# Tail work of the two output projections and two feed-forwards (post-norm, residual, next norm) interleaved with the matmul stream by column count under a fixed PE order

A Trainium2 kernel in Tile, reviewed for correctness before it was run.

## The reference

~~~python
import jax, jax.numpy as jnp
from jax import lax
import numpy as np
D_MODEL = 1024
BATCH = 1
SEQ = 1024
DEPTH = 2
N_A = DEPTH // 2
N_B = DEPTH - N_A
N_META = 16
A_EXPAND = 128
A_HEADS = D_MODEL // A_EXPAND
A_DV = D_MODEL // A_HEADS
A_CHUNK = 64
B_HEADS = 16
B_HDIM = D_MODEL // B_HEADS
Q_BLOCK = 128
FG_BIAS_INIT = 2.0
D_FF = ((8 * D_MODEL // 3 + 63) // 64) * 64
CONV_W = 3
EPS = 1e-6
kernel_name = "yoco_hgrn2_fox_hybrid"
def rmsnorm(x, g):
    xf = x.astype(jnp.float32)
    y = xf * lax.rsqrt(jnp.mean(xf * xf, axis=-1, keepdims=True) + EPS)
    return (y * g.astype(jnp.float32)).astype(x.dtype)
def causal_dwconv(u, w):
    C = u.shape[-1]
    return lax.conv_general_dilated(
        u, w[:, None, :].astype(u.dtype), window_strides=(1,),
        padding=[(CONV_W - 1, 0)], dimension_numbers=("NWC", "WIO", "NWC"),
        feature_group_count=C)
def conv_ffn(x, w_up, conv_w, w_down):
    u = causal_dwconv(x @ w_up, conv_w)
    gate, val = jnp.split(u, 2, axis=-1)
    return (jax.nn.silu(gate) * val) @ w_down
def gla_chunks(q, k, v, logf, s0):
    b = jnp.cumsum(logf, axis=3)
    b_last = b[..., -1:, :]
    q_in = q * jnp.exp(b)
    k_in = k * jnp.exp(-b)
    k_out = k * jnp.exp(b_last - b)
    C = q.shape[3]
    causal = jnp.tril(jnp.ones((C, C), dtype=bool))
    attn = jnp.where(causal, jnp.einsum("bhnck,bhnsk->bhncs", q_in, k_in), 0.0)
    o_intra = jnp.einsum("bhncs,bhnsv->bhncv", attn, v)
    dS = jnp.einsum("bhnck,bhncv->bhnkv", k_out, v)
    decay = jnp.exp(b_last[..., 0, :])
    def step(S, inp):
        d, ds = inp
        return d[..., :, None] * S + ds, S
    S_fin, S_in = lax.scan(step, s0, (jnp.moveaxis(decay, 2, 0), jnp.moveaxis(dS, 2, 0)))
    S_in = jnp.moveaxis(S_in, 0, 2)
    o_inter = jnp.einsum("bhnck,bhnkv->bhncv", q_in, S_in)
    return o_intra + o_inter, S_fin
def hgrn2_mixer(x, w_in, lb, head_gain, w_out):
    Bsz, T, _ = x.shape
    q, f_pre, i, g = jnp.split(x @ w_in, 4, axis=-1)
    f = lb + (1.0 - lb) * jax.nn.sigmoid(f_pre.astype(jnp.float32))
    logf = jnp.log(f)
    k = 1.0 - f
    def heads(t):
        return t.astype(jnp.float32).reshape(Bsz, T, A_HEADS, -1).transpose(0, 2, 1, 3)
    qh, kh, vh, lh = heads(q), heads(k), heads(i), heads(logf)
    def meta_part(t):
        return t[:, :, :N_META][:, :, None]
    def real_part(t):
        return t[:, :, N_META:].reshape(Bsz, A_HEADS, -1, A_CHUNK, t.shape[-1])
    s0 = jnp.zeros((Bsz, A_HEADS, A_EXPAND, A_DV), jnp.float32)
    o_meta, s_meta = gla_chunks(meta_part(qh), meta_part(kh), meta_part(vh), meta_part(lh), s0)
    o_real, _ = gla_chunks(real_part(qh), real_part(kh), real_part(vh), real_part(lh), s_meta)
    o = jnp.concatenate([o_meta.reshape(Bsz, A_HEADS, N_META, A_DV),
                         o_real.reshape(Bsz, A_HEADS, T - N_META, A_DV)], axis=2)
    o = o.transpose(0, 2, 1, 3)
    o = o * lax.rsqrt(jnp.mean(o * o, axis=-1, keepdims=True) + EPS)
    o = o * head_gain.astype(jnp.float32).reshape(A_HEADS, A_DV)
    o = o.reshape(Bsz, T, D_MODEL).astype(x.dtype) * jax.nn.silu(g)
    return o @ w_out
def shared_kv(h, kv_norm, kv_w, fg_b):
    Bsz, T, _ = h.shape
    proj = rmsnorm(h, kv_norm) @ kv_w
    k = proj[..., :D_MODEL].reshape(Bsz, T, B_HEADS, B_HDIM).transpose(0, 2, 1, 3)
    v = proj[..., D_MODEL:2 * D_MODEL].reshape(Bsz, T, B_HEADS, B_HDIM).transpose(0, 2, 1, 3)
    zf = proj[..., 2 * D_MODEL:].astype(jnp.float32) + fg_b.astype(jnp.float32)
    c = jnp.cumsum(jax.nn.log_sigmoid(zf), axis=1).transpose(0, 2, 1)
    return k, v, c
def fox_mixer(x, w_q, w_out, k, v, c):
    Bsz, T, _ = x.shape
    q = (x @ w_q).reshape(Bsz, T, B_HEADS, B_HDIM).transpose(0, 2, 1, 3)
    scale = 1.0 / np.sqrt(B_HDIM).astype(np.float32)
    bounds = [(0, N_META)] + [(N_META + n * Q_BLOCK, N_META + (n + 1) * Q_BLOCK)
                              for n in range((T - N_META) // Q_BLOCK)]
    outs = []
    for s, e in bounds:
        logits = jnp.einsum("bhqd,bhkd->bhqk", q[:, :, s:e], k[:, :, :e]).astype(jnp.float32) * scale
        logits = logits + (c[:, :, s:e, None] - c[:, :, None, :e])
        mask = jnp.arange(s, e)[:, None] >= jnp.arange(e)[None, :]
        p = jax.nn.softmax(jnp.where(mask, logits, -1e30), axis=-1)
        outs.append(jnp.einsum("bhqk,bhkd->bhqd", p.astype(v.dtype), v[:, :, :e]))
    o = jnp.concatenate(outs, axis=2).transpose(0, 2, 1, 3).reshape(Bsz, T, D_MODEL)
    return o @ w_out
def setup_inputs(seed: int = 0) -> dict:
    key = jax.random.key(seed)
    ks = jax.random.split(key, 16)
    D = D_MODEL
    def nrm(k, shape, scale):
        return jax.random.normal(k, shape, jnp.float32) * scale
    return {
        "x": nrm(ks[0], (BATCH, SEQ, D), 1.0),
        "meta_tokens": nrm(ks[1], (N_META, D), 1.0),
        "norm_gains": 1.0 + nrm(ks[2], (DEPTH, 4, D), 0.05),
        "a_w_in": nrm(ks[3], (N_A, D, 4 * D), D ** -0.5),
        "a_lb_logits": nrm(ks[4], (N_A + 1, D), 0.1),
        "a_head_norm": 1.0 + nrm(ks[5], (N_A, D), 0.05),
        "a_w_out": nrm(ks[6], (N_A, D, D), D ** -0.5),
        "kv_norm": 1.0 + nrm(ks[7], (D,), 0.05),
        "kv_w": nrm(ks[8], (D, 2 * D + B_HEADS), D ** -0.5),
        "fg_b": FG_BIAS_INIT + nrm(ks[9], (B_HEADS,), 0.1),
        "b_w_q": nrm(ks[10], (N_B, D, D), D ** -0.5),
        "b_w_out": nrm(ks[11], (N_B, D, D), D ** -0.5),
        "ffn_w_up": nrm(ks[12], (DEPTH, D, 2 * D_FF), D ** -0.5),
        "ffn_conv": nrm(ks[13], (DEPTH, CONV_W, 2 * D_FF), CONV_W ** -0.5),
        "ffn_w_down": nrm(ks[14], (DEPTH, D_FF, D), D_FF ** -0.5),
    }
def reference(x, meta_tokens, norm_gains, a_w_in, a_lb_logits, a_head_norm, a_w_out,
              kv_norm, kv_w, fg_b, b_w_q, b_w_out, ffn_w_up, ffn_conv, ffn_w_down):
    Bsz = x.shape[0]
    meta = jnp.broadcast_to(meta_tokens[None].astype(x.dtype), (Bsz, N_META, D_MODEL))
    h = jnp.concatenate([meta, x], axis=1)
    lb_all = jnp.cumsum(jax.nn.softmax(a_lb_logits.astype(jnp.float32), axis=0), axis=0)
    k_sh = v_sh = c_sh = None
    for l in range(DEPTH):
        g = norm_gains[l]
        hn = rmsnorm(h, g[0])
        if l < N_A:
            mix = hgrn2_mixer(hn, a_w_in[l], lb_all[l], a_head_norm[l], a_w_out[l])
        else:
            if l == N_A:
                k_sh, v_sh, c_sh = shared_kv(h, kv_norm, kv_w, fg_b)
            j = l - N_A
            mix = fox_mixer(hn, b_w_q[j], b_w_out[j], k_sh, v_sh, c_sh)
        h = h + rmsnorm(mix, g[1])
        ff = conv_ffn(rmsnorm(h, g[2]), ffn_w_up[l], ffn_conv[l], ffn_w_down[l])
        h = h + rmsnorm(ff, g[3])
    return h[:, N_META:]
_drawn_inputs = setup_inputs
def setup_inputs(seed=0):
    import zlib
    import numpy as np
    out = dict(_drawn_inputs(seed))
    spreads = {}
    factors = {}
    for name, (base, spread) in spreads.items():
        noise = np.random.default_rng([zlib.crc32(name.encode()), seed]).standard_normal(out[name].shape)
        drawn = base * np.exp(spread * noise) if base else spread * noise
        out[name] = __import__('jax').numpy.asarray(drawn.astype(out[name].dtype))
    for name, factor in factors.items():
        out[name] = (out[name] * factor).astype(out[name].dtype)
    return out
~~~

## The kernel before

This version passed the check below.

Parts that the change does not touch are left out, as marked.

~~~python
from contextlib import ExitStack
import concourse.bass as bass
import concourse.tile as tile
from concourse import mybir
from concourse.masks import make_identity
from concourse._compat import with_exitstack
F32 = mybir.dt.float32
F32R = mybir.dt.float32r
BF16 = mybir.dt.bfloat16
I8 = mybir.dt.int8
U32 = mybir.dt.uint32
AF = mybir.ActivationFunctionType
ALU = mybir.AluOpType
AX = mybir.AxisListType
PSUM = bass.MemoryType.PSUM
P = 128
D = 1024
KT = D // P
NMETA = 16
SEQ = 1024
T = NMETA + SEQ
HEADS = 8
CH = 64
NPAIR = SEQ // (2 * CH)
DFF = 2752
FT = (DFF + P - 1) // P
EPS = 1e-6
BLK_A = [(0, 356), (356, 342), (698, 342)]
BLK_B = [(14, 342), (356, 342), (698, 342)]
BH = 16
HD = 64
HID = [(j * P, P) for j in range(DFF // P)] + [(DFF // P * P, DFF % P)]
CHUNKS = [[0, 1, FT - 1], [2, 3, 4], *[[j, j + 1, j + 2] for j in range(5, 17, 3)], [17, 18, 19, 20]]
OFF, OFF_W0, OFF_W = 1000, 0, 300
LAG, LAG2 = 1, 1
AHEAD, RUSH, SLACK = 2, 2, 5000
KSLACK, GSLACK, GLEAD, GL0, GL7 = 3000, 10000, 0.75, 0.5, 0.3
QR = 128
SMB = {"u": 2, "y": 2, "sq": 2, "sq2": 1, "acc": 2, "rstd": 1, "res": 2}
PSB = {"pj": 2, "g": 3, "pd": 2, "po": 1}
@with_exitstack
def tile_yoco(ctx: ExitStack, tc: tile.TileContext, hT, gains, lbl, w_in, head_g, w_oa,
              kv_w, fg_b, w_q, w_ob, w_up, convw, w_dn, out):
    nc = tc.nc
    A, V, G, PE = nc.scalar, nc.vector, nc.gpsimd, nc.tensor
    cst = ctx.enter_context(tc.tile_pool(name="cst", bufs=1))
    ar = ctx.enter_context(tc.tile_pool(name="ar", bufs=1))
    sm = ctx.enter_context(tc.tile_pool(name="sm", bufs=1))
    ps = ctx.enter_context(tc.tile_pool(name="ps", bufs=1, space=PSUM))
    cnt = [0]
# ... lines 51 to 53 left out
    def unit(i, name, dt=F32):
        return ar.tile([P, D if i in (30, 31) else T], dt, tag=f"u{i}", name=nm(name))
    def psum(tag):
        return ps.tile([P, 512], F32, tag=tag, name=nm(tag), bufs=PSB[tag])
    def tmp(tag, n, dt=F32):
        return sm.tile([P, 358], dt, tag=tag, name=nm(tag), bufs=SMB[tag])[:, :n]
    def f(ap):
        return ap.bitcast(F32)
    ident = cst.tile([P, P], F32, name="ident")
    make_identity(nc, ident)
    ones = cst.tile([P, P], F32, name="ones")
    V.memset(ones, 1.0 / D)
    eps = cst.tile([P, 1], F32, name="eps")
    V.memset(eps, EPS)
    gsb = cst.tile([P, 9, KT], F32, name="gsb")
    nc.sync.dma_start(gsb, gains)
    cw = cst.tile([P, 2 * FT - 1, 3], F32, name="cw")
    halos = cst.tile([P, 12, 2], F32, name="halos")
# ... lines 72 to 74 left out
    class Weights:
        def __init__(self, raws, slots, offset=OFF):
            self.raws, self.slots, self.r, self.s, self.offset = raws, slots, 0, 0, offset
        def load(self, parts, name):
            raw = unit(self.raws[self.r % len(self.raws)], "raw")
            self.r += 1
            a, b = self.slots[self.s % len(self.slots)]
            self.s += 1
            wh = unit(a, name + "h", F32R)
            wl = unit(b, name + "l", F32R)
            with tc.high_priority(offset=self.offset):
                for dst, src in parts(raw):
                    nc.sync.dma_start(dst, src)
            return raw, wh, wl
        def cols(self, w, c0s, gain=None, name="w"):
            n = P // len(c0s)
            r3 = lambda raw: raw[:, :D].rearrange("p (k c) -> p k c", c=P)
            raw, wh, wl = self.load(
                lambda raw: [(r3(raw)[:, :, i * n:(i + 1) * n], w[:, c0:c0 + n].rearrange("(k p) c -> p k c", p=P))
                             for i, c0 in enumerate(c0s)], name)
            if gain is not None:
                G.tensor_mul(r3(raw), r3(raw), gain.unsqueeze(2).to_broadcast([P, KT, P]))
            with tc.high_priority(offset=self.offset):
                split(wh[:, :D], wl[:, :D], raw[:, :D])
            return lambda kt: (wh[:, kt * P:(kt + 1) * P], wl[:, kt * P:(kt + 1) * P])
        def rows(self, w, r0, n=P, name="w"):
            raw, wh, wl = self.load(lambda raw: [(raw[i:i + n, :D], w[r0:r0 + n, :]) for i in range(0, P, n)], name)
            with tc.high_priority(offset=self.offset):
                A.copy(wh[:, :D], raw[:, :D])
                if n < P:
                    G.memset(wl[n:, :D].bitcast(U32), 0)
                V.tensor_sub(wl[:n, :D], raw[:n, :D], f(wh[:n, :D]))
            return lambda ot: (wh[:, ot * P:(ot + 1) * P], wl[:, ot * P:(ot + 1) * P])
    def mm3s(pt, pairs, sl):
        n = len(pairs)
        for j, ((wh, wl), (xh, xl)) in enumerate(pairs):
            PE.matmul(pt, wh, xh[:, sl], start=(j == 0), stop=False)
            if xl is not None:
                PE.matmul(pt, wh, xl[:, sl], start=False, stop=False)
            PE.matmul(pt, wl, xh[:, sl], start=False, stop=(j == n - 1))
            yield (2 + (xl is not None)) * pt.shape[-1]
    def mm3(pt, pairs, sl):
        for _ in mm3s(pt, pairs, sl):
            pass
    def rstd_of(accs, r=None):
        n = accs[0].shape[-1]
        cs = [slice(c, min(c + QR, n)) for c in range(0, n, QR)]
        pt = psum("pd")
        for j, c in enumerate(cs):
            for i, acc in enumerate(accs):
                PE.matmul(pt[:c.stop - c.start, j:j + 1], acc[:, c], ones[:, :1], start=(i == 0), stop=(i == len(accs) - 1))
        q = sm.tile([P, 4], F32, tag="rq", name=nm("rq"), bufs=2)
        m = cs[-1].stop - cs[-1].start
        k = len(cs) - (m < QR)
        for rows, j in ((QR, slice(0, k)), (m, slice(k, len(cs))))[:1 + (m < QR)]:
            A.activation(q[:rows, j], pt[:rows, j], AF.Sqrt, bias=eps[:rows])
            V.reciprocal(q[:rows, j], q[:rows, j])
        dg = tmp("rstd", n)
        pr = psum("pd")[:, :n]
        for j, c in enumerate(cs):
            m = c.stop - c.start
            V.tensor_scalar(dg[:m, c], ident[:m, :m], q[:m, j:j + 1], float(D), ALU.mult, ALU.mult)
            PE.matmul(pr[:, c], ones[:m], dg[:m, c], start=True, stop=True)
        if r is None:
            return pr
        A.copy(r, pr)
    def sumsq(acc, src, tag="sq", eng=G):
        if acc is None:
            acc = tmp("acc", src.shape[-1])
            A.activation(acc, src, AF.Square)
        else:
            sq = tmp(tag, src.shape[-1])
            A.activation(sq, src, AF.Square)
            eng.tensor_add(acc, acc, sq)
        return acc
    def post(acc, m, sl, gpost, res, keep, pre=None, more=None):
        n = sl.stop - sl.start
        r1 = rstd_of([acc])
        acc = None
        for kt in range(KT):
            mk = m[kt][:, sl]
            if more is None or kt % 4 < 2:
                rs = tmp("res", n)
            elif isinstance(more, int):
                ru = unit(more, "res") if kt % 2 == 0 else ru
                rs = ru[:, (kt % 2) * 350:][:, :n]
            else:
                rs = tmp(more[kt % 2], n)
            nc.sync.dma_start(rs, res[kt][:, sl])
            V.scalar_tensor_tensor(mk, mk, gsb[:, gpost, kt:kt + 1], r1, ALU.mult, ALU.mult)
            V.tensor_add(mk, mk, rs)
            dst = keep(kt, sl)
            nc.sync.dma_start(dst, mk[:, n - dst.shape[-1]:])
            if pre is not None:
                split_gain(pre[1][kt], mk, pre[0], kt, sl)
                acc = sumsq(acc, mk, "sq2")
        yield
        if pre is not None:
            rstd_of([acc], pre[2][:, sl])
    def overlap(blocks, work, done, then=None):
        def row_tiles(b):
            t0, n = blocks[b]
            acc = None
            for i in range(KT):
                acc = work(acc, i, slice(t0, t0 + n))
                yield
            behind.append(done(acc, slice(t0, t0 + n)))
        def some(g, k=99):
            while k and next(g, g) is not g:
                k -= 1
        behind = []
        nb = len(blocks)
        for b in range(nb):
            g = row_tiles(b)
            some(g, LAG)
            if b:
                if b > 1:
                    next(behind[b - 2], None)
                next(behind[b - 1])
            some(g)
        g = then(0) if then else iter(())
        some(g, LAG2)
        next(behind[nb - 1])
        next(behind[nb - 2], None)
        some(g)
        for b in range(1, nb):
            g = then(b) if then else iter(())
            if b == nb - 1:
                next(behind[b], None)
            some(g)
    def weave(a, wa, b, wb, lead):
        ca, cb, live = 0, lead * wb, 3
        while live:
            want_b = live == 2 or live == 3 and cb * wa <= ca * wb
            for is_b in (want_b, not want_b):
                if not live >> is_b & 1:
                    continue
                x = next(b if is_b else a, 0)
                if x == 0:
                    live &= ~(1 << is_b)
                elif x is not None:
                    if is_b:
                        cb += x
                    else:
                        ca += x
                if x is not None:
                    break
            else:
                assert False, "both streams wait"
    def split_gain(x, src, g, kt, sl):
        xh, xl = x[0][:, sl], x[1][:, sl]
        if g is None:
            return split(xh, xl, src)
        g = gsb[:, g, kt:kt + 1]
        A.mul(xh, src, g)
        V.scalar_tensor_tensor(xl, src, g, f(xh), ALU.mult, ALU.subtract)
    h_dram = [nc.dram_tensor(f"h{j}", [KT, P, T], F32, kind="Internal").ap() for j in range(3)]
    o_dram = nc.dram_tensor("ob", [KT, P, T], F32, kind="Internal").ap()
    c_dram = nc.dram_tensor("csum", [BH, T], F32, kind="Internal").ap()
    hn = [(unit(kt, f"hnh{kt}", F32R), unit(8 + kt, f"hnl{kt}", F32R)) for kt in range(KT)]
    x0 = [unit(16 + kt, f"x{kt}") for kt in range(KT)]
    r0 = unit(45, "r0")
    hTv = hT.rearrange("(k p) t -> k p t", p=P)
    W = Weights([30, 31, 36, 37], [(24, 25), (26, 27), (28, 29), (42, 43)], OFF_W0)
    def take(i):
        sl = slice(BLK_A[i][0], BLK_A[i][0] + BLK_A[i][1])
        for kt in range(KT):
            nc.sync.dma_start(x0[kt][:, sl], hTv[kt][:, sl])
            split_gain(hn[kt], x0[kt][:, sl], 0, kt, sl)
    def norm0(i):
        sl = slice(BLK_A[i][0], BLK_A[i][0] + BLK_A[i][1])
        accs = [None, None]
        for kt in range(KT):
            accs[kt % 2] = sumsq(accs[kt % 2], x0[kt][:, sl], eng=V if i == 0 and kt % 2 else G)
        rstd_of(accs, r0[:, sl])
    w0 = [W.cols(w_in, [D])]
    take(0)
    w0.extend(W.cols(w_in, [c * D]) for c in (3, 2, 0))
    hg = cst.tile([P, KT], F32, name="hg")
    nc.sync.dma_start(hg, head_g)
    lb2 = cst.tile([P, 2, KT], F32, name="lb2")
    nc.sync.dma_start(lb2, lbl)
    lmx = cst.tile([P, KT], F32, name="lmx")
    V.tensor_max(lmx, lb2[:, 0], lb2[:, 1])
    for j in range(2):
        V.tensor_sub(lb2[:, j], lb2[:, j], lmx)
    A.activation(lb2, lb2, AF.Exp)
    V.tensor_add(lmx, lb2[:, 0], lb2[:, 1])
    V.reciprocal(lmx, lmx)
    V.tensor_mul(lmx, lb2[:, 0], lmx)
    fa = cst.tile([P, KT], F32, name="fa")
    V.tensor_scalar(fa, lmx, -0.5, 0.5, ALU.mult, ALU.add)
    nfa = cst.tile([P, KT], F32, name="nfa")
    V.tensor_scalar(nfa, fa, -1.0, None, ALU.mult)
    fb = cst.tile([P, KT], F32, name="fb")
# ... lines 270 to 275 left out
    cmask = cst.tile([P, P], I8, name="cmask")
    G.memset(cmask, 1)
    G.affine_select(cmask, cmask, pattern=[[1, P]], compare_op=ALU.is_ge, fill=0, base=0, channel_multiplier=-1)
    V.memset(cmask[0:CH, CH:P], 0)
    at = unit(44, "at")
    G.memset(at, 0.0)
    mt = cst.tile([P, 2, P], F32, name="mt")
    G.memset(mt, 0.0)
    am = cst.tile([P, NMETA], F32, name="am")
    G.memset(am, 0.0)
    o_u = [None] * HEADS
    t3 = lambda u: u[:, :D].rearrange("p (j v) -> p j v", v=P)
    pr = lambda j: slice(NMETA + j * P, NMETA + (j + 1) * P)
    W = Weights([30, 31], [(24, 25), (26, 27), (28, 29)], OFF_W)
    hd = [dict() for _ in range(HEADS)]
    GCOL, DCOL = 4 * (32 * P + 8 * CH + 8 * P + T + 3 * NMETA), 4 * 3 * T * KT
    def inputs(h):
        d = hd[h]
        hs = slice(h, h + 1)
        def forget_gate(pt, sl):
            if sl.start == 0:
                d["s"] = unit(33, "s")
            s_u = d["s"][:, sl]
            V.tensor_mul(s_u, pt, r0[:, sl])
            A.activation(s_u, s_u, AF.Tanh, scale=0.5)
        def output_gate(pt, sl):
            if sl.start == 0:
                d["sg"] = unit(38 + h % 2, "sg")
            sg, th = d["sg"][:, sl], tmp("y", sl.stop - sl.start)
            V.tensor_mul(sg, pt, r0[:, sl])
            A.activation(th, sg, AF.Tanh, scale=0.5)
            V.scalar_tensor_tensor(sg, th, 1.0, sg, ALU.add, ALU.mult)
        def values(pt, sl):
            if sl.start == 0:
                d["v"] = unit(37, "vT")
            V.tensor_mul(d["v"][:, sl], pt, r0[:, sl])
        def queries(pt, sl):
            if sl.start == 0:
                d["q"] = unit(40, "qi")
            V.tensor_mul(d["q"][:, sl], pt, r0[:, sl])
            if h:
                decayed(sl)
        def decayed(sl):
            G.tensor_mul(d["q"][:, sl], d["q"][:, sl], d["e"][:, sl])
        def decays():
            s_u, lf, b_u, d_u = d["s"], unit(34, "lf"), unit(35, "b"), unit(36, "d")
            A.activation(lf, s_u, AF.Ln, scale=fa[:, hs], bias=fb[:, hs])
            V.tensor_scalar(s_u, s_u, nfa[:, hs], fa[:, hs], ALU.mult, ALU.add)
            V.tensor_tensor_scan(b_u, smask, lf, 0.0, ALU.mult, ALU.add)
            V.tensor_sub(d_u[:, :NMETA], b_u[:, NMETA - 1:NMETA].to_broadcast([P, NMETA]), b_u[:, :NMETA])
# ... lines 326 to 332 left out
        def keys():
            V.tensor_mul(d["ki"], d["ki"], d["s"])
            V.tensor_mul(d["ko"], d["ko"], d["s"])
        def project(w, block, done, tag="pj"):
            t0, n = block
            pt, sl = psum(tag)[:, :n], slice(t0, t0 + n)
# ... lines 339 to 366 left out
    def recurrence(h):
# ... lines 368 to 384 left out
        decay = sm.tile([P, 3, NPAIR], F32, tag="decay", name=nm("decay"))
# ... lines 386 to 389 left out
        for b4 in range(2):
            pt, px = psum("g"), psum("pd")
            for j4 in range(4):
                s = pr(4 * b4 + j4)
                PE.matmul(pt[:, j4 * P:(j4 + 1) * P], ki[:, s], qi[:, s], start=True, stop=True)
                yield 4 * P
                PE.matmul(px[:, j4 * CH:(j4 + 1) * CH], ko[:, s], qi[:, s.start + CH:s.stop], start=True, stop=True)
                yield 4 * CH
            js = slice(4 * b4, 4 * b4 + 4)
            V.copy_predicated(atv[:, js], cmask.unsqueeze(1).to_broadcast([P, 4, P]), pt.rearrange("p (j v) -> p j v", v=P))
            A.copy(atv[:CH, js, CH:], px[:CH, :4 * CH].rearrange("p (j t) -> p j t", t=CH))
        pm = psum("g")
        PE.matmul(pm[:, :NMETA], ki[:, :P], qi[:, :NMETA], start=True, stop=True)
        V.copy_predicated(am[:NMETA], cmask[:NMETA, :NMETA], pm[:NMETA, :NMETA])
        for u, c in ((ko, 0), (qi, 1)):
            V.tensor_mul(c4(u)[:, :, c], c4(u)[:, :, c], decay[:, 1 - c].unsqueeze(2).to_broadcast([P, NPAIR, CH]))
        yield 4 * NMETA
        yield KSLACK
        yield from turn(ko, kt_, 1)
        pm = psum("g")
        PE.matmul(pm[:, :P], mt[:, 1], mt[:, 0], start=True, stop=True)
        V.tensor_copy(S[:, 0], pm[:, :P])
        yield 4 * P
        for j0, j1 in ((0, 4), (4, NPAIR - 1)):
            pd = psum("pd")
            for j in range(j0, j1):
                PE.matmul(pd[:, (j - j0) * P:(j - j0 + 1) * P], kt_[:, j], vt[:, j], start=True, stop=True)
                yield 4 * P
            for j in range(j0, j1):
                V.scalar_tensor_tensor(S[:, j + 1], S[:, j], decay[:, 2, j:j + 1], pd[:, (j - j0) * P:(j - j0 + 1) * P],
                                       ALU.mult, ALU.add)
        o_u[h] = o = unit(16 + h, f"o{h}")
        sq = unit(43, "sq")
        def evacuate(sl, pt):
            A.copy(o[:, sl], pt)
            A.activation(sq[:, sl], pt, AF.Square)
        pm = psum("g")
        PE.matmul(pm[:, :NMETA], mt[:, 0], am, start=True, stop=True)
        evacuate(slice(0, NMETA), pm[:, :NMETA])
        yield 4 * NMETA
        for b4 in range(2):
            po = psum(("po", "g")[b4])
            for j in range(4 * b4, 4 * b4 + 4):
                oc = slice(j % 4 * P, (j % 4 + 1) * P)
                PE.matmul(po[:, oc], vt[:, j], atv[:, j], start=True, stop=False)
                yield 4 * P
                PE.matmul(po[:, oc], S[:, j], qi[:, pr(j)], start=False, stop=True)
                yield 4 * P
            evacuate(slice(NMETA + 512 * b4, NMETA + 512 * b4 + 512), po)
        yield GSLACK
        rt = unit(42, "rt")
        for t0, n in BLK_A:
            sl = slice(t0, t0 + n)
            pn = psum("g")[:, :n]
            PE.matmul(pn, ones, sq[:, sl], start=True, stop=True)
            A.activation(rt[:, sl], pn, AF.Ln, scale=float(D // P), bias=eps)
            A.activation(rt[:, sl], rt[:, sl], AF.Exp, scale=-0.5)
            V.scalar_tensor_tensor(rt[:, sl], rt[:, sl], hg[:, hs], sg[:, sl], ALU.mult, ALU.mult)
            V.tensor_mul(o[:, sl], o[:, sl], rt[:, sl])
            yield 4 * n
    for _ in inputs(0):
        pass
    for h in range(HEADS - 1):
        with tc.manual_schedule(engines={mybir.EngineType.PE}):
            weave(recurrence(h), GCOL + GSLACK + KSLACK, inputs(h + 1), DCOL * GLEAD, -GL0 if h == 0 else 0.0)
    def mixer_out(o, w, blocks, WW, mix, done, then):
        mx = [None] * KT
        def part(kts):
            x = []
            for kt in kts:
                *ou, src = o(kt)
                split(*(t[:, blocks[0][0]:] for t in (*ou, src)))
                x.append((WW.rows(w, kt * P), ou))
            return x
        def one():
            x = part(range(4))
            for ot in range(KT):
                mx[ot] = unit(mix[ot], f"mix{ot}")
                for t0, n in blocks:
                    pt, sl = psum("pj")[:, :n], slice(t0, t0 + n)
                    yield from mm3s(pt, [(wt(ot), ou) for wt, ou in x], sl)
                    A.copy(mx[ot][:, sl], pt)
        def two():
            x = part(range(4, 8))
            def work(acc, ot, sl):
                pt = psum("pj")[:, :sl.stop - sl.start]
                mm3(pt, [(wt(ot), ou) for wt, ou in x], sl)
                with tc.high_priority(offset=OFF):
                    V.tensor_add(mx[ot][:, sl], mx[ot][:, sl], pt)
                    return sumsq(acc, mx[ot][:, sl])
            overlap(blocks, work, lambda acc, sl: done(acc, mx, sl), then)
        return one, two
    W = Weights([30, 31], [(24, 25), (26, 27), (28, 29), (38, 32), (37, 41), (42, 43), (39, 44), (24, 25)])
    class Parts:
        def __init__(self, units):
            self.units, self.x = units, {}
        def __getitem__(self, kt):
            if kt not in self.x:
                self.x[kt] = tuple(unit(i, f"x{kt}", F32R) for i in self.units[2 * kt:2 * kt + 2])
            return self.x[kt]
    r1 = unit(40, "r1")
    keep = lambda j: lambda kt, sl: h_dram[j][kt][:, sl]
    def ffn(l, blocks, x, r, WW, hid, accu, done, then=None):
        acc_u = [None] * KT
        ups = []
        def conv(pt, j, last, sl):
# ... lines 496 to 498 left out
            V.tensor_mul(u[:, 2:], pt, r()[:, sl])
            if last is None:
                G.memset(u[:, :2], 0.0)
            else:
# ... lines 503 to 505 left out
            V.scalar_tensor_tensor(y, u[:, :n], cw[:, j, 0:1], y, ALU.mult, ALU.add)
            nh = halos[:, count["halo"] % 12]
            count["halo"] += 1
            G.tensor_copy(nh, u[:, n:])
            return y, nh
        def tile_up(j):
            c0, m = HID[j]
            ua, ub = hid[count["hid"] % len(hid)]
            hh, hl = unit(ua, f"h{j}", F32R), unit(ub, f"h{j}", F32R) if m == P else None
            count["hid"] += 1
            ws = [WW.cols(w_up[l], [c0]), WW.cols(w_up[l], [DFF + c0])] if m == P else [WW.cols(w_up[l], [c0, DFF + c0])]
            halo = [None, None]
            def block(t0, n):
                sl, y = slice(t0, t0 + n), []
                for i, w in enumerate(ws):
                    if i:
                        yield
                    pt = psum("pj")[:, :n]
                    mm3(pt, [(w(kt), x[kt]) for kt in range(KT)], sl)
                    with tc.high_priority(offset=OFF):
                        yi, halo[i] = conv(pt, j + i * FT, halo[i], sl)
                    y.append(yi)
                if m < P:
                    y.append(tmp("y", n))
                    A.copy(y[1][:m], y[0][m:2 * m])
                yg, yv = y[0][:m], y[1][:m]
                A.activation(yg, yg, AF.Silu)
                V.tensor_mul(yv, yv, yg)
                if m == P:
                    split(hh[:, sl], hl[:, sl], yv)
                else:
                    A.copy(hh[:m, sl], yv)
                    V.tensor_sub(hh[m:, sl], yv, f(hh[:m, sl]))
                yield
            return (hh, hl), block
        def first(b):
            if not ups:
                nc.sync.dma_start(cw, convw[:, l])
                ups.extend(tile_up(j) for j in CHUNKS[0])
            for _, block in ups:
                yield from block(*blocks[b])
        def rest():
            for ci, ch in enumerate(CHUNKS):
                hs = [h_ for h_, _ in ups] if ci == 0 else []
                for j in ch if ci else []:
                    h_, block = tile_up(j)
                    for t0, n in blocks:
                        for _ in block(t0, n):
                            pass
                    hs.append(h_)
                downs(ci, hs, [WW.rows(w_dn[l], *HID[j]) for j in ch])
        def downs(ci, hs, ws):
            def down(ot, sl):
                pt = psum("g")[:, :sl.stop - sl.start]
                mm3(pt, [(w(ot), h_) for w, h_ in zip(ws, hs)], sl)
                with tc.high_priority(offset=OFF):
                    if ci == 0:
                        A.copy(acc_u[ot][:, sl], pt)
                    else:
                        V.tensor_add(acc_u[ot][:, sl], acc_u[ot][:, sl], pt)
            def work(acc, ot, sl):
                down(ot, sl)
                with tc.high_priority(offset=OFF):
                    return sumsq(acc, acc_u[ot][:, sl])
            if ci == len(CHUNKS) - 1:
                overlap(blocks, work, lambda acc, sl: done(acc, acc_u, sl), then)
                return
            for ot in range(KT):
                if ci == 0:
                    acc_u[ot] = unit(accu[ot], f"acc{ot}")
                for t0, n in blocks:
                    down(ot, slice(t0, t0 + n))
        count = {"hid": 0, "halo": 0}
        return first, rest
    XA = [0, 1, 2, 3, 8, 9, 10, 11, 20, 21, 22, 23, 26, 27, 28, 29]
    x1, y = Parts(XA), Parts(XA)
    WU = Weights([30, 31, 45], [(38, 32), (37, 41), (42, 43), (39, 44), (24, 25)])
    first, rest = ffn(0, BLK_A, x1, lambda: r1, WU, [(16, 33), (17, 34), (18, 35), (19, 36)], [4, 5, 6, 7, 12, 13, 14, 15],
                      lambda acc, m, sl: post(acc, m, sl, 3, h_dram[0], keep(1), (None, y, r2), ("u", "y")),
                      (lambda b: heads0(b)))
    oh, ol = [0, 1, 2, 3, 16, 17, 18, 19], [8, 9, 10, 11, 33, 34, 35, 36]
    one, two = mixer_out(lambda kt: (unit(oh[kt], f"oh{kt}", F32R), unit(ol[kt], f"ol{kt}", F32R), o_u[kt]),
                         w_oa, BLK_A, W, [4, 5, 6, 7, 12, 13, 14, 15],
                         lambda acc, m, sl: post(acc, m, sl, 1, hTv, keep(0), (2, x1, r1)),
                         first)
    with tc.manual_schedule(engines={mybir.EngineType.PE}):
        weave(recurrence(HEADS - 1), GCOL + GSLACK + KSLACK, one(), 3 * 4 * KT * T, GL7)
    two()
    r2 = unit(40, "r2")
    QT, NQ = 114, 9
    identb = cst.tile([P, QT], BF16, name="identb")
    V.tensor_copy(identb, ident[:, :QT])
    maskb = cst.tile([P, QT], BF16, name="maskb")
    G.memset(maskb, 0.0)
    G.affine_select(maskb, maskb, pattern=[[-1, QT]], compare_op=ALU.is_ge, fill=1e30, base=0, channel_multiplier=1)
    fgb = cst.tile([BH, 1], F32, name="fgb")
# ... lines 602 to 611 left out
    def zf(i, wf, z, za, zc):
        t0, n = BLK_A[i]
        pt, sl = psum("pj")[:, :n], slice(t0, t0 + n)
        for kt in range(KT):
            for j in range(2):
                PE.matmul(pt[:64], wf[:, kt], y[kt][j][:, sl], start=(kt + j == 0), stop=(kt + j == KT))
        A.copy(za[:, sl], pt[32:32 + BH])
        V.tensor_add(z[:, sl], za[:, sl], pt[:BH])
        V.tensor_mul(z[:, sl], z[:, sl], r2[:BH, sl])
    def forget(i, wf, z, za, zc):
        t0, n = BLK_A[i]
        sl = slice(t0, t0 + n)
        A.activation(za[:, sl], z[:, sl], AF.Abs, bias=fgb)
        A.activation(za[:, sl], za[:, sl], AF.Exp, scale=-1.0)
# ... lines 626 to 628 left out
        V.memset(z[:, sl], 1.0)
        V.tensor_tensor_scan(zc[:, sl], z[:, sl], za[:, sl], zc[:, t0 - 1:t0] if i else 0.0, ALU.mult, ALU.add)
        nc.sync.dma_start(c_dram[:, sl], zc[:, sl])
    KS, QS, VS, CN = [24, 25], [(33, 34), (6, 7)], [[35, 36], [4, 5]], [12, 13]
    PU = [14, 15, 39, 44, 38, 19]
    NB = len(BLK_B)
    NG = 2 * KT * NB
    lo, hi = slice(0, HD), slice(HD, P)
    WA = Weights([30, 31], [(37, 41), (42, 43), (39, 44)])
    KEYS = [(0, BLK_B[0][0] + QT)] + [(BLK_B[0][0] + k * QT, QT) for k in range(1, NQ)]
# ... lines 639 to 642 left out
    def rot(key, slots):
        count[key] += 1
        return slots[(count[key] - 1) % len(slots)]
    def pieces(w):
        k = -(-w // 512)
        b = [2 * round(w * j / k / 2) for j in range(k)] + [w]
        return list(zip(b[:-1], b[1:]))
    def project(which, hp, i):
        p = pair[hp]
        if which not in p:
            src, c0, g, u = {"k": (kv_w, 0, 8, 17), "v": (kv_w, D, 8, 16), "q": (w_q, 0, 4, 18)}[which]
            p[which] = (WA.cols(src, [c0 + hp * P], gsb[:, g]), unit(u, which))
        w, dst = p[which]
        t0, n = (BLK_B if which == "q" else BLK_A)[i]
        pt, sl = psum("pj")[:, :n], slice(t0, t0 + n)
        yield from mm3s(pt, [(w(kt), y[kt]) for kt in range(KT)], sl)
        while hp and which != "v" and ("split", 2 * hp - 1, i) not in seen:
            yield None
        with tc.high_priority(offset=OFF):
            if which == "q":
                V.scalar_tensor_tensor(dst[:, sl], pt, -HD ** -0.5, r2[:, sl], ALU.mult, ALU.mult)
            else:
# ... lines 665 to 722 left out
    def score_steps(s):
# ... lines 724 to 726 left out
        for i in range(3):
            q0 = g0 + i * QT
            kn = q0 + QT
            L = unit(rot("p", PU), "L")
            c4 = sm.tile([P, 8], F32, tag="c4", name=nm("c4"), bufs=4)[:QT]
# ... lines 732 to 748 left out
    def sum_steps(s):
# ... lines 750 to 756 left out
        def turned(kt):
# ... lines 758 to 761 left out
            for i in range(f0, 3):
                PE.transpose(pt[:kw, i * QT:(i + 1) * QT], pu[i][0][:QT, k0:k0 + kw], ident[:QT, :QT])
            ts = slice(f0 * QT, gn)
            th, tl = pTh[:kw, c0:c0 + gn], pTl[:kw, c0:c0 + gn]
            with tc.high_priority(offset=OFF):
                A.copy(th[:, ts], pt[:kw, ts])
                V.tensor_sub(tl[:, ts], pt[:kw, ts], f(th[:, ts]))
            pT[kt] = th, tl, ts
            return 2 * (gn - f0 * QT)
        def summed(kt):
            th, tl, ts = pT[kt]
            v = (p["vs"][j][:, kt] if kt < 8 else p["tail"][:, j])[:th.shape[0]]
            PE.matmul(av[:, ts], v, th[:, ts], start=(kt == 0), stop=False)
            PE.matmul(av[:, ts], v, tl[:, ts], start=False, stop=(kt == nk - 1))
            return 2 * (gn - ts.start)
        for kt in range(nk + AHEAD):
# ... lines 778 to 781 left out
        r, r_ = (hi, lo) if j else (lo, hi)
        hp, sl = n // 2, slice(g0, g0 + gn)
        ot = o_last[0][:, sl] if hp == KT - 1 else tmp("sq", gn)
        A.copy(ot[r], av[r, :gn])
        V.tensor_add(ot[r], ot[r], av[r_, :gn])
        if hp < KT - 1:
            nc.sync.dma_start(o_dram[hp][r, sl], ot[r])
    def scores_ahead():
        def prepare(s):
            n, i = divmod(s, NB)
            while n < 2 * KT and not all((x, n // 2, i) in seen for x in "kq"):
                yield None
            if n < 2 * KT and ("split", n, i) not in seen:
                halves(n, i)
        def soon(s):
            yield from prepare(s)
            if s >= NG - 2 * NB:
                yield from prepare(s + NB)
        for s in range(2):
            yield from soon(s)
        yield from score_steps(0)
        for s in range(NG):
            n, g = divmod(s, NB)
            yield from soon(s + 2)
            if s == NG - 2 * NB:
                o_last.append(unit(35, "o7"))
            while not all(("turn", n // 2, i) in seen for i in range(min(g + 2, NB))):
                yield None
            sums, wm = list_steps(s)
            sc = score_steps(s + 1) if s + 1 < NG else iter(())
            ws = sum(2 * (BLK_B[(s + 1) % NB][0] + (i + 1) * QT) + QT for i in range(3))
            cm, cs, more = 0, 0, True
            for x in sums:
                cm += x
                yield x
                while more and cs * wm <= cm * ws * RUSH:
                    x = next(sc, None)
                    if x is None:
                        more = False
                    else:
                        cs += x
                        yield x
            yield from sc
            yield SLACK
    def list_steps(s):
# ... lines 827 to 834 left out
        else:
            x = o_last[0]
        return unit(oh[kt], f"oh{kt}", F32R), unit(ol[kt], f"ol{kt}", F32R), x
    W = Weights([30, 31], [(37, 41), (42, 43), (16, 40), (17, 18), (39, 44), (4, 5), (33, 34), (24, 35)])
    WU = Weights([30, 31, 45], [(38, 19), (33, 34), (35, 36), (24, 25), (39, 44)])
    x3 = Parts([0, 1, 2, 3, 8, 9, 10, 11, 37, 41, 42, 43, 16, 40, 17, 18])
    outv = out.rearrange("(k p) t -> k p t", p=P)
    def heads0(i):
        if i == 0:
            with tc.high_priority(offset=OFF):
                zs.extend(zweights())
        for which in ("zkvq" if i == NB - 1 else "kvqz"):
            if which == "z":
                zf(i, *zs)
                forget(i, *zs)
            else:
                for _ in project(which, 0, i):
                    pass
            yield
        if i:
            turn(0, i - 1)
        if i == NB - 1:
            turn(0, i)
    zs = []
    rest()
    WA = Weights([30, 31], [(37, 41), (42, 43)])
    pTh, pTl = unit(32, "pTh", F32R), unit(45, "pTl", F32R)
    first, rest = ffn(1, BLK_B, x3, lambda: r3, WU, [(4, 12), (5, 13), (6, 14), (7, 15)], [20, 21, 22, 23, 26, 27, 28, 29],
                      lambda acc, m, sl: post(
                          acc, m, sl, 7, h_dram[2],
                          lambda kt, sl: outv[kt][:, max(sl.start - NMETA, 0):sl.stop - NMETA], None, ("u", "y")))
    one, two = mixer_out(oload, w_ob, BLK_B, W, [26, 27, 28, 29, 20, 21, 22, 23],
                         lambda acc, m, sl: post(acc, m, sl, 5, h_dram[1], keep(2), (6, x3, r3)),
                         first)
    wa = sum(2 * (g0 + (i + 1) * QT) + QT + 4 * QT * -(-(g0 + (i + 1) * QT) // P) for g0, _ in BLK_B for i in range(3))
    wb = (KT - 1) * (3 * 3 * T * KT) + 3 * 4 * KT * (T - B0)
    with tc.manual_schedule(engines={mybir.EngineType.PE}):
        weave(scores_ahead(), 2 * KT * wa + NG * SLACK, dense(), wb, 0.0)
    r3 = unit(32, "r3")
# ... lines 874 to 898 left out
def kernel(**inputs):
    import numpy as np
    import concourse.bacc as _bacc
    from concourse.bass_utils import run_bass_kernel_spmd as _run
    nc = _bacc.Bacc("TRN2", target_bir_lowering=False, num_devices=1)
    arrays = layout(inputs)
    args = [nc.dram_tensor(n, a.shape, mybir.dt.from_np(a.dtype), kind="ExternalInput").ap() for n, a in arrays.items()]
    args.append(nc.dram_tensor("out_0_dram", [D, SEQ], F32, kind="ExternalOutput").ap())
    with tile.TileContext(nc) as tc:
        tile_yoco(tc, *args)
    r = _run(nc, [arrays], core_ids=[0])
    return np.ascontiguousarray(r.results[0]["out_0_dram"].T)[None]
~~~

## The change

The post-norm, residual add and next-norm statistics of each token block should never make the PE wait. `rstd_of` and `post` become generators that stop before each matmul that needs a result from another engine. `overlap` counts the matmul columns issued and resumes each tail after `LAG_SUM`, `LAG_ROOT` and `LAG_NEXT` columns, with the PE order fixed by `tc.manual_schedule`. The broadcast of the post-norm scale moves to the `po` bank, so that `pd` stays free for the sums.

~~~diff
--- before.py
+++ after.py
@@ -31,9 +31,9 @@
 HD = 64
 HID = [(j * P, P) for j in range(DFF // P)] + [(DFF // P * P, DFF % P)]
 CHUNKS = [[0, 1, FT - 1], [2, 3, 4], *[[j, j + 1, j + 2] for j in range(5, 17, 3)], [17, 18, 19, 20]]
 OFF, OFF_W0, OFF_W = 1000, 0, 300
-LAG, LAG2 = 1, 1
+LAG_SUM, LAG_ROOT, LAG_NEXT = 6500, 7600, 37000
 AHEAD, RUSH, SLACK = 2, 2, 5000
 KSLACK, GSLACK, GLEAD, GL0, GL7 = 3000, 10000, 0.75, 0.5, 0.3
 QR = 128
 SMB = {"u": 2, "y": 2, "sq": 2, "sq2": 1, "acc": 2, "rstd": 1, "res": 2}
@@ -112,12 +112,9 @@
             if xl is not None:
                 PE.matmul(pt, wh, xl[:, sl], start=False, stop=False)
             PE.matmul(pt, wl, xh[:, sl], start=False, stop=(j == n - 1))
             yield (2 + (xl is not None)) * pt.shape[-1]
-    def mm3(pt, pairs, sl):
-        for _ in mm3s(pt, pairs, sl):
-            pass
-    def rstd_of(accs, r=None):
+    def rstd_of(accs, r=None, tag="pd"):
         n = accs[0].shape[-1]
         cs = [slice(c, min(c + QR, n)) for c in range(0, n, QR)]
         pt = psum("pd")
         for j, c in enumerate(cs):
@@ -129,12 +126,15 @@
         for rows, j in ((QR, slice(0, k)), (m, slice(k, len(cs))))[:1 + (m < QR)]:
             A.activation(q[:rows, j], pt[:rows, j], AF.Sqrt, bias=eps[:rows])
             V.reciprocal(q[:rows, j], q[:rows, j])
         dg = tmp("rstd", n)
-        pr = psum("pd")[:, :n]
         for j, c in enumerate(cs):
             m = c.stop - c.start
             V.tensor_scalar(dg[:m, c], ident[:m, :m], q[:m, j:j + 1], float(D), ALU.mult, ALU.mult)
+        yield LAG_ROOT
+        pr = psum(tag)[:, :n]
+        for j, c in enumerate(cs):
+            m = c.stop - c.start
             PE.matmul(pr[:, c], ones[:m], dg[:m, c], start=True, stop=True)
         if r is None:
             return pr
         A.copy(r, pr)
@@ -148,9 +148,9 @@
             eng.tensor_add(acc, acc, sq)
         return acc
     def post(acc, m, sl, gpost, res, keep, pre=None, more=None):
         n = sl.stop - sl.start
-        r1 = rstd_of([acc])
+        r1 = yield from rstd_of([acc], tag="po")
         acc = None
         for kt in range(KT):
             mk = m[kt][:, sl]
             if more is None or kt % 4 < 2:
@@ -167,42 +167,37 @@
             nc.sync.dma_start(dst, mk[:, n - dst.shape[-1]:])
             if pre is not None:
                 split_gain(pre[1][kt], mk, pre[0], kt, sl)
                 acc = sumsq(acc, mk, "sq2")
-        yield
         if pre is not None:
-            rstd_of([acc], pre[2][:, sl])
+            yield LAG_NEXT
+            yield from rstd_of([acc], pre[2][:, sl])
     def overlap(blocks, work, done, then=None):
-        def row_tiles(b):
-            t0, n = blocks[b]
-            acc = None
-            for i in range(KT):
-                acc = work(acc, i, slice(t0, t0 + n))
-                yield
-            behind.append(done(acc, slice(t0, t0 + n)))
-        def some(g, k=99):
-            while k and next(g, g) is not g:
-                k -= 1
-        behind = []
-        nb = len(blocks)
-        for b in range(nb):
-            g = row_tiles(b)
-            some(g, LAG)
-            if b:
-                if b > 1:
-                    next(behind[b - 2], None)
-                next(behind[b - 1])
-            some(g)
-        g = then(0) if then else iter(())
-        some(g, LAG2)
-        next(behind[nb - 1])
-        next(behind[nb - 2], None)
-        some(g)
-        for b in range(1, nb):
-            g = then(b) if then else iter(())
-            if b == nb - 1:
-                next(behind[b], None)
-            some(g)
+        def main():
+            for t0, n in blocks:
+                acc = None
+                for i in range(KT):
+                    acc = yield from work(acc, i, slice(t0, t0 + n))
+                yield done(acc, slice(t0, t0 + n))
+            for b in range(len(blocks) if then else 0):
+                yield from then(b)
+        at, behind = 0, []
+        with tc.manual_schedule(engines={mybir.EngineType.PE}):
+            for x in main():
+                if isinstance(x, int):
+                    at += x
+                else:
+                    behind.append([at + LAG_SUM, x])
+                for y in list(behind):
+                    if y[0] <= at:
+                        k = next(y[1], None)
+                        if k is None:
+                            behind.remove(y)
+                        else:
+                            y[0] = at + k
+            for _, g in behind:
+                for _ in g:
+                    pass
     def weave(a, wa, b, wb, lead):
         ca, cb, live = 0, lead * wb, 3
         while live:
             want_b = live == 2 or live == 3 and cb * wa <= ca * wb
@@ -245,9 +240,10 @@
         sl = slice(BLK_A[i][0], BLK_A[i][0] + BLK_A[i][1])
         accs = [None, None]
         for kt in range(KT):
             accs[kt % 2] = sumsq(accs[kt % 2], x0[kt][:, sl], eng=V if i == 0 and kt % 2 else G)
-        rstd_of(accs, r0[:, sl])
+        for _ in rstd_of(accs, r0[:, sl]):
+            pass
     w0 = [W.cols(w_in, [D])]
     take(0)
     w0.extend(W.cols(w_in, [c * D]) for c in (3, 2, 0))
     hg = cst.tile([P, KT], F32, name="hg")
@@ -472,9 +468,9 @@
         def two():
             x = part(range(4, 8))
             def work(acc, ot, sl):
                 pt = psum("pj")[:, :sl.stop - sl.start]
-                mm3(pt, [(wt(ot), ou) for wt, ou in x], sl)
+                yield from mm3s(pt, [(wt(ot), ou) for wt, ou in x], sl)
                 with tc.high_priority(offset=OFF):
                     V.tensor_add(mx[ot][:, sl], mx[ot][:, sl], pt)
                     return sumsq(acc, mx[ot][:, sl])
             overlap(blocks, work, lambda acc, sl: done(acc, mx, sl), then)
@@ -517,12 +513,10 @@
             halo = [None, None]
             def block(t0, n):
                 sl, y = slice(t0, t0 + n), []
                 for i, w in enumerate(ws):
-                    if i:
-                        yield
                     pt = psum("pj")[:, :n]
-                    mm3(pt, [(w(kt), x[kt]) for kt in range(KT)], sl)
+                    yield from mm3s(pt, [(w(kt), x[kt]) for kt in range(KT)], sl)
                     with tc.high_priority(offset=OFF):
                         yi, halo[i] = conv(pt, j + i * FT, halo[i], sl)
                     y.append(yi)
                 if m < P:
@@ -535,9 +529,8 @@
                     split(hh[:, sl], hl[:, sl], yv)
                 else:
                     A.copy(hh[:m, sl], yv)
                     V.tensor_sub(hh[m:, sl], yv, f(hh[:m, sl]))
-                yield
             return (hh, hl), block
         def first(b):
             if not ups:
                 nc.sync.dma_start(cw, convw[:, l])
@@ -556,16 +549,16 @@
                 downs(ci, hs, [WW.rows(w_dn[l], *HID[j]) for j in ch])
         def downs(ci, hs, ws):
             def down(ot, sl):
                 pt = psum("g")[:, :sl.stop - sl.start]
-                mm3(pt, [(w(ot), h_) for w, h_ in zip(ws, hs)], sl)
+                yield from mm3s(pt, [(w(ot), h_) for w, h_ in zip(ws, hs)], sl)
                 with tc.high_priority(offset=OFF):
                     if ci == 0:
                         A.copy(acc_u[ot][:, sl], pt)
                     else:
                         V.tensor_add(acc_u[ot][:, sl], acc_u[ot][:, sl], pt)
             def work(acc, ot, sl):
-                down(ot, sl)
+                yield from down(ot, sl)
                 with tc.high_priority(offset=OFF):
                     return sumsq(acc, acc_u[ot][:, sl])
             if ci == len(CHUNKS) - 1:
                 overlap(blocks, work, lambda acc, sl: done(acc, acc_u, sl), then)
@@ -573,9 +566,10 @@
             for ot in range(KT):
                 if ci == 0:
                     acc_u[ot] = unit(accu[ot], f"acc{ot}")
                 for t0, n in blocks:
-                    down(ot, slice(t0, t0 + n))
+                    for _ in down(ot, slice(t0, t0 + n)):
+                        pass
         count = {"hid": 0, "halo": 0}
         return first, rest
     XA = [0, 1, 2, 3, 8, 9, 10, 11, 20, 21, 22, 23, 26, 27, 28, 29]
     x1, y = Parts(XA), Parts(XA)
@@ -846,12 +840,11 @@
         for which in ("zkvq" if i == NB - 1 else "kvqz"):
             if which == "z":
                 zf(i, *zs)
                 forget(i, *zs)
+                yield 2 * KT * BLK_A[i][1]
             else:
-                for _ in project(which, 0, i):
-                    pass
-            yield
+                yield from project(which, 0, i)
         if i:
             turn(0, i - 1)
         if i == NB - 1:
             turn(0, i)
~~~

## The check

The check is the build for the chip, then a run in the instruction-level simulator with its race detector on. The run must end, and the outputs must be finite and agree with the reference within bounds. The ways it can end:

A. it passes
B. a data race: two accesses to the same memory (SBUF, PSUM or DRAM) that nothing orders, a PSUM bank conflict among them
C. a semaphore race: a wait that different increments can meet, or an increment or clear that is not ordered with a wait and can change what the wait sees
D. deadlock or hang: instructions wait on each other for ever, whether the build finds the cycle, the simulator stops, or the run times out
E. NaN or inf turns up in an output or on the way
F. wrong values: finite, but they differ from the reference by more than the check allows
G. a read of memory that was never written or still holds another tile's data, or an access out of bounds
H. the build refuses the kernel: no space, an operand or instruction that the hardware rules do not allow, or a check of the builder such as low-precision accumulation
I. the chip stops the program with an error

## The review, before the run

**What orders tail and consumer now.** The old `overlap` called `next(behind[b], None)` before the last `then(b)`. The new one resumes a tail only when `y[0] <= at`. A consumer in `then(b)` is therefore correct only if the column arithmetic places the tail's write earlier in the code. Tile takes dependencies from code order, so a read traced too early becomes an earlier read of unwritten bytes, not a wait. Each call has to be counted.

Below, S1 to S4 are the four resumptions of `post`: sum, root with residual, next sum, and the write `A.copy(r, pr)`.

**Row tiles, BLK_A.** Each row tile is 12n columns in steps of 3n. The blocks end at 34176, 67008 and 99840.
- Tail 0: S1 41358, S2 49566, S3 87528, S4 95736.
- Tail 1: S1 74190, S2 82398, next due at 119398.
- Tail 2: due at 106340.

**Layer 0 `two()`, then `first`.** Each `first(b)` is 120n columns, so they start at 99840, 142560 and 183600. `r1` is written at 95736, 128676 and 162054, each before the `conv` that reads it. The `x1` blocks are written at 49566, 82398 and 115860. Safe.

**Layer 1 `two()`, BLK_B.** `r3` is written at 94392, 127224 and 160056. The `first` calls start at 98496, 139536 and 180576. Safe.

**Feed-forward 0, then `heads0`.** This is the shortest `then`.
- `heads0(0)` runs k and v at 1068 a step to 116928, q at 1026 a step to 125136, and z of 5696 to 130832.
- Tail 2 has S1 at 107316 and S2 at 115860, so S3 is due at 152860.
- Tail 1 has S3 at 120006 and S4 at 130832, before `heads0(1)`. Safe.
- `heads0(1)` runs k to 139040, v to 147248 and q to 155456. S3 of tail 2 runs at 153404, so S4 is due at 161004.
- z of block 1 yields 5472, giving 160928. That is 76 columns short, so S4 does not run.
- `turn(0, i - 1)` is a plain call and yields nothing.
- `heads0(2)` uses the order `"zkvq"`, so `zf(2)` is traced at once, with no yield before it.
- `zf` contains `V.tensor_mul(z[:, sl], z[:, sl], r2[:BH, sl])` over columns 698 to 1040. The only visible writer of those columns is S4 of tail 2, which runs at 166400, after `zf` and `forget`.

`y` for block 2 exists from 115860, so the `zf` matmuls are fine. Only `r2` is missing. `r2` is `unit(40, "r2")`, in the slot that held `r1`. Its first write, at block 0, gave it the slot, but columns 698 onward still hold `r1`'s bytes. The later `A.copy` is ordered after the read as a write-after-read, so this is neither a race nor a deadlock. The simulator should refuse the read.

**Slots under the fixed PE order.**
- `rstd` has one buffer. Its S1–S2 and S3–S4 intervals never overlap, feed-forward 0's [120006,130832] and [153404,166400] included.
- `acc` has two buffers. `acc` of block 2, at 71112, waits for the reader at 74190. Tail 1's second `acc`, at 82398, waits for the reader at 87528. No PE instruction in between needs either tile.
- `po`, `pd`, `pj` and `g` make 1+2+2+3 = 8 banks, and other engines free all of them.
- The `res`, `u` and `y` tiles that `post` takes are freed without a later matmul.
- The final feed-forward has `pre=None`, and only tail 2 remains for the drain. Safe.

**Other checks.**
- `project` with `hp=0` skips its `yield None`, so only integers and tails reach `overlap`.
- `norm0` exhausts the generator, and the visible `mm3` callers are all converted.
- The numerics are unchanged; only the order moves.

The least trusted place is the hand-over from S4 of tail 2 to `zf(2)`. The remaining doubt is the part of `project` not shown, which could yield more columns. The estimate `wb`, 3·3·T·KT columns for each head pair, suggests it does not.

A 0.07, B 0.01, C 0.01, D 0.06, E 0.03, F 0.03, G 0.76, H 0.02, I 0.01

Forecast: G

## The result

The version read memory that it had not written, or went out of bounds.

~~~text
RuntimeError: Attempt to read data for sbuf tensor r2_829_6128 (id: 512) accessed memory that's potentially conflicting with
  - r1_525_4228 (line 55, id: 303)
~~~

## The repair

A later version passed the same check. Against the failing version:

~~~diff
--- before.py
+++ after.py
@@ -26,19 +26,19 @@
 FT = (DFF + P - 1) // P
 EPS = 1e-6
 BLK_A = [(0, 356), (356, 342), (698, 342)]
 BLK_B = [(14, 342), (356, 342), (698, 342)]
 BH = 16
 HD = 64
 HID = [(j * P, P) for j in range(DFF // P)] + [(DFF // P * P, DFF % P)]
 CHUNKS = [[0, 1, FT - 1], [2, 3, 4], *[[j, j + 1, j + 2] for j in range(5, 17, 3)], [17, 18, 19, 20]]
 OFF, OFF_W0, OFF_W = 1000, 0, 300
-LAG_SUM, LAG_ROOT, LAG_NEXT = 6500, 7600, 37000
+LAG_SUM, LAG_ROOT, LAG_NEXT = 6500, 7600, 31000
 AHEAD, RUSH, SLACK = 2, 2, 5000
 KSLACK, GSLACK, GLEAD, GL0, GL7 = 3000, 10000, 0.75, 0.5, 0.3
 QR = 128
 SMB = {"u": 2, "y": 2, "sq": 2, "sq2": 1, "acc": 2, "rstd": 1, "res": 2}
 PSB = {"pj": 2, "g": 3, "pd": 2, "po": 1}
 @with_exitstack
 def tile_yoco(ctx: ExitStack, tc: tile.TileContext, hT, gains, lbl, w_in, head_g, w_oa,
               kv_w, fg_b, w_q, w_ob, w_up, convw, w_dn, out):
     nc = tc.nc
@@ -173,26 +173,29 @@
             yield from rstd_of([acc], pre[2][:, sl])
     def overlap(blocks, work, done, then=None):
         def main():
             for t0, n in blocks:
                 acc = None
                 for i in range(KT):
                     acc = yield from work(acc, i, slice(t0, t0 + n))
                 yield done(acc, slice(t0, t0 + n))
             for b in range(len(blocks) if then else 0):
+                for _ in all_behind[b]:
+                    pass
                 yield from then(b)
-        at, behind = 0, []
+        at, behind, all_behind = 0, [], []
         with tc.manual_schedule(engines={mybir.EngineType.PE}):
             for x in main():
                 if isinstance(x, int):
                     at += x
                 else:
                     behind.append([at + LAG_SUM, x])
+                    all_behind.append(x)
                 for y in list(behind):
                     if y[0] <= at:
                         k = next(y[1], None)
                         if k is None:
                             behind.remove(y)
                         else:
                             y[0] = at + k
             for _, g in behind:
                 for _ in g:
~~~

## Which parts matter

Each of these was run through the same check:

- only the part of the repair at lines 35 to 35 (from `LAG_SUM, LAG_ROOT, LAG_NEXT = 6500, 7600, 37000`) of the failing version: passed the check
- only the part of the repair at lines 182 to 183 (from `yield from then(b)`) of the failing version: was refused by the build ("IndexError: list index out of range /   line 589, in tile_yoco: two() /   line 478, in two: overlap(blocks, work, lambda acc, sl: done(acc, mx, sl), then)")

## Why

The fault is an order of tracing. `zf` for block 2 reads `r2` over columns 698 to 1040 before the code that writes them has been traced. The read is `V.tensor_mul(z[:, sl], z[:, sl], r2[:BH, sl])`. The write is `A.copy(r, pr)` at the end of tail 2 of feed-forward 0. Before the change, `next(behind[b], None)` ran ahead of the last `then(b)` and forced that write first. After it, only the column count `if y[0] <= at:` decides.

The arithmetic, in columns issued:

- The row tiles of feed-forward 0 end at 99840, so tail 2 is due at 106340. It resumes at 107316, and again at 115860 after `LAG_ROOT`.
- `LAG_NEXT` of 37000 makes it due at 152860. It resumes at 153404, inside the q projection of `heads0(1)`, and yields `LAG_ROOT` again, so its write is due at 161004.
- `heads0(1)` ends its q projection at 155456, and `yield 2 * KT * BLK_A[i][1]` adds 5472, giving 160928. The write is 76 columns short and does not run.
- `turn(0, i - 1)` is called plainly and yields nothing to `overlap`. `heads0(2)` takes the order `"zkvq"`, so `zf` and `forget` are traced before its first yield. The write is resumed only at 166400.

`r2 = unit(40, "r2")` shares slot 40 with `r1`. The first write of `r2`, for block 0, gave it the slot, and block 1 has been written too, but columns from 698 on still hold `r1`'s bytes. That is what the tool reports: a read for `r2_829_6128` that meets `r1_525_4228`. The later `A.copy` comes after the read in code order, so it cannot supply the read, and no wait is missing.

In the repair, the line that removes the fault is `LAG_SUM, LAG_ROOT, LAG_NEXT = 6500, 7600, 31000`. Run alone, it passed. Tail 2 is then due at 146860, resumes at 147248, is due again at 154848 and writes `r2` at 155456. That is before `heads0(2)`. It is a real cure for these shapes, because the write now precedes the read in code order. It still leaves correctness to a tuned constant: by the same count the write precedes the read for any value up to 36518 (not run, and the slots not recounted for other values).

The loop over `all_behind[b]` before `yield from then(b)` is the structural guard: it drains tail `b` before its consumer, whatever the lags. With 31000 it finds every tail already finished in the three `overlap` calls that pass a `then`, so by count it does nothing. The run of lines 182 to 183 alone does not test the guard. It lacked `all_behind.append(x)`, so the list stayed empty and the build stopped with `IndexError: list index out of range`. The complete guard with `LAG_NEXT` at 37000 is not run. It should also cure the fault, since it restores the order that the old code forced.

The message gives neither the reading instruction nor the columns. That it is `zf` of block 2 follows from the count, which finds no other reader of `r2` ahead of its write in the printed code. Part of `project` is left out; the count takes its yields to be those of `mm3s`, and both the failure and the pass agree with that.

## On a chip

By the code, it would do harm: the read would find the `r1` scales left in those columns, so `z`, and with it the forget-gate sums of block 2, would carry the wrong normalisation with nothing to stop the program. This rests on the code's slot sharing and trace order; no chip run is shown, and the size of the output error is not known.

## The review in hindsight

The review was right in letter and place. The deciding step was to treat `y[0] <= at` as the only thing that orders a tail before its consumer, and then to count each `overlap` call to the end: "That is 76 columns short, so S4 does not run." It also checked three facts that close the case: `turn` is called plainly, `heads0(2)` starts with `z`, and `r2` sits in `r1`'s slot, so the outcome is a refused read and not a race or a hang.

The tool named exactly that pair of tiles. The one admitted doubt, the hidden part of `project`, was weighed against the `wb` estimate, and the result agrees with that reading. No real flaw shows.

## What to carry to other kernels

When an explicit "finish this before that" call is replaced by a cost or column budget, list every consumer and count whether its producer is traced first in each use, the shortest consumer above all. Tile takes dependencies from code order, so a producer that is traced late leaves an early read with nothing to wait for. Here a constant alone made the check pass, so also look for a forced drain before the consumer; and a part of a repair that fails because its other half is missing says nothing about that repair.
